# A change to a kernel

A Trainium2 kernel in Tile. Each change is traced through the code before it is run; then its result is given, and at the end why.

## The inputs

From the reference program:

~~~python
D_MODEL = 1024
BATCH = 1
SEQ = 1024
DEPTH = 2
N_MIXERS = 2
N_A_LAYERS = (DEPTH + 1) // 2
N_B_LAYERS = DEPTH // 2
CHUNK = 128
GATE_WIDTH = D_MODEL
GATE_GROUPS = 8
GATE_GROUP_DIM = GATE_WIDTH // GATE_GROUPS
WINDOW_DILATIONS = ((128, 1), (512, 4), (2048, 16))
N_DIL_GROUPS = len(WINDOW_DILATIONS)
ATT_HEADS = 8
HEAD_DIM = 64
ATT_WIDTH = ATT_HEADS * HEAD_DIM
N_BUCKETS = 32
MAX_EXACT = N_BUCKETS // 2
REL_MAX_DISTANCE = max(w for w, _ in WINDOW_DILATIONS)
D_FF = 4 * D_MODEL
EPS = 1e-6
NEG_INF = -1e30
kernel_name = "interleaved_gmlp_dilated_attention_trunk"
_drawn_inputs = setup_inputs
def setup_inputs(seed: int = 0) -> dict:
    key = jax.random.key(seed)
    ks = jax.random.split(key, 16)
    f32 = jnp.float32
    nrm = lambda k, shape, s: jax.random.normal(k, shape, f32) * s
    qkv_cols = 3 * N_DIL_GROUPS * ATT_HEADS * HEAD_DIM
    return {
        "x": jax.random.normal(ks[0], (BATCH, SEQ, D_MODEL), f32),
        "mix_norm_g": 1.0 + nrm(ks[1], (DEPTH, D_MODEL), 0.05),
        "mlp_norm_g": 1.0 + nrm(ks[2], (DEPTH, D_MODEL), 0.05),
        "final_norm_g": 1.0 + nrm(ks[3], (D_MODEL,), 0.05),
        "a_w_in": nrm(ks[4], (N_A_LAYERS, D_MODEL, 2 * GATE_WIDTH), D_MODEL ** -0.5),
        "a_ln_g": 1.0 + nrm(ks[5], (N_A_LAYERS, GATE_WIDTH), 0.05),
        "a_ln_b": nrm(ks[6], (N_A_LAYERS, GATE_WIDTH), 0.02),
        "a_w_s": nrm(ks[7], (N_A_LAYERS, GATE_GROUPS, CHUNK, CHUNK), CHUNK ** -0.5),
        "a_b_s": 1.0 + nrm(ks[8], (N_A_LAYERS, GATE_GROUPS, CHUNK), 0.1),
        "a_w_out": nrm(ks[9], (N_A_LAYERS, GATE_WIDTH, D_MODEL), GATE_WIDTH ** -0.5),
        "b_w_qkv": nrm(ks[10], (N_B_LAYERS, D_MODEL, qkv_cols), D_MODEL ** -0.5),
        "b_w_out": nrm(ks[11], (N_B_LAYERS, ATT_WIDTH, D_MODEL), ATT_WIDTH ** -0.5),
        "rel_bias": nrm(ks[12], (N_BUCKETS, N_DIL_GROUPS * ATT_HEADS), 0.5),
        "w_up": nrm(ks[13], (DEPTH, D_MODEL, D_FF), D_MODEL ** -0.5),
        "w_down": nrm(ks[14], (DEPTH, D_FF, D_MODEL), D_FF ** -0.5),
    }
def setup_inputs(seed=0):
    import zlib
    import numpy as np
    out = dict(_drawn_inputs(seed))
    spreads = {}
    factors = {'a_ln_g': 2.7, 'a_ln_b': 6.621}
    for name, (base, spread) in spreads.items():
        noise = np.random.default_rng([zlib.crc32(name.encode()), seed]).standard_normal(out[name].shape)
        drawn = base * np.exp(spread * noise) if base else spread * noise
        out[name] = __import__('jax').numpy.asarray(drawn.astype(out[name].dtype))
    for name, factor in factors.items():
        out[name] = (out[name] * factor).astype(out[name].dtype)
    return out
~~~

## The kernel

This version passes the check below. Parts that the changes do not touch are left out, as marked.

~~~python
from contextlib import ExitStack
import numpy as np
import concourse.bass as bass
import concourse.tile as tile
from concourse import mybir
from concourse._compat import with_exitstack
from concourse.masks import make_identity
F32 = mybir.dt.float32
F32R = mybir.dt.float32r
AF = mybir.ActivationFunctionType
ALU = mybir.AluOpType
PSUM = bass.MemoryType.PSUM
DRAM = bass.MemoryType.DRAM
P = 128
D = 1024
S = 1024
HALF = 512
KT = D // P
EPS = 1e-6
NEG = 1e30
BIG = 3.0e38
DIL = (1, 4, 16)
VEC = 384
def half(s):
    return slice(s * HALF, (s + 1) * HALF)
def blk(b, n=1):
    return slice(b * P, (b + n) * P)
class Event:
    def __init__(self):
        self.t = None
class Flow:
    def __init__(self):
        self.t, self.side = 0.0, []
    def add(self, gen, after=0.0):
        self.side.append([gen, (None, self.t + after)])
    def pe(self, ns):
        self.t += ns
    def ready(self, s):
        ev, at = s[1]
        if ev is None:
            return at
        return None if ev.t is None else ev.t + at
# ... lines 43 to 48 left out
    def pump(self):
        while True:
            for s in self.side:
                at = self.ready(s)
                if at is not None and at <= self.t:
                    self.step(s)
                    break
            else:
                return
    def run(self, ns):
        self.t += ns
        self.pump()
    def until(self, there):
        while not there():
            at = [a for a in (self.ready(s) for s in self.side) if a is not None]
            self.t = max(self.t, min(at))
            self.pump()
    def drain(self):
        while self.side:
            at = [a for a in (self.ready(s) for s in self.side) if a is not None]
            self.t = max(self.t, min(at))
            self.pump()
ORDER = (1, 2, 0)
COL = 0.422
# ... lines 73 to 86 stand in the diff
    psm = ctx.enter_context(tc.tile_pool(name="psm", bufs=MMB, space=PSUM))
    psa = ctx.enter_context(tc.tile_pool(name="psa", bufs=8 - MMB, space=PSUM))
# ... lines 89 to 99 stand in the diff
        def __init__(self, t):
            self.hi, self.lo = t[:, 0, :], t[:, 1, :]
        def split(self, src):
            n = src.shape[1]
            split(self.hi[:, 0:n], self.lo[:, 0:n], src)
            return self
        def both(self):
            return self.hi, self.lo
    def pair(name="y"):
        return Pair(slot((P, 2, HALF), F32R, name))
    def wpair(name="wp"):
        return Pair(wpool.tile([P, 2, HALF], F32R, tag="w", name=name))
    def raw():
        return tpool.tile([P, HALF], F32, tag="r", name="r", bufs=4)
    def load(src, t=None):
        src, n = src if isinstance(src, list) else [src], 0
        t = raw() if t is None else t
        for x in src:
            nc.sync.dma_start(t[:, n:n + x.shape[1]], x)
            n += x.shape[1]
        return t[:, 0:n]
    def mm_bank():
        return psm.tile([P, HALF], F32, tag="mm", name="mm")
    def at_bank():
        return psa.tile([P, HALF], F32, tag="at", name="at")
# ... lines 125 to 132 left out
        flow.pe(TRANSPOSE)
    vec = const.tile([P, 7, KT], F32, name="vec")
    nc.scalar.dma_start(vec, vecs)
    ident = const.tile([P, P], F32, name="ident")
    make_identity(nc, ident)
    ones = const.tile([P, P], F32, name="ones")
    nc.vector.memset(ones, 1.0)
    scalars = small.tile([P, 2], F32, name="scalars", bufs=1)
# ... lines 141 to 153 stand in the diff
    def mm(bank, w, cols, x, ks=None):
        hi, lo = w
        n = len(cols)
        for k in range(n) if ks is None else ks:
            c = cols[k]
            flow.until(lambda: len(x) > k)
            matmul(bank, hi[:, c], x[k][0], start=(k == 0), stop=False)
            matmul(bank, hi[:, c], x[k][1], start=False, stop=False)
            matmul(bank, lo[:, c], x[k][0], start=False, stop=(k == n - 1))
            flow.pump()
    KCOLS = [blk(k) for k in range(KT)]
    def rsqrt(src, scale, out=None):
        n = src.shape[1]
        sd = small.tile([P, n], F32, tag="sd", name="sd")
        nc.scalar.activation(sd, src, AF.Sqrt, bias=eps, scale=scale)
        v = small.tile([P, n], F32, tag="rv", name="rv")
        nc.vector.tensor_scalar(v, src, scale, EPS, op0=ALU.mult, op1=ALU.add)
# ... lines 171 to 178 left out
    class Square:
# ... lines 180 to 182 left out
        def add(self, k):
            sq = temp()[:, 0:self.n]
            nc.scalar.activation(sq, h[k][:, self.cols], AF.Square)
            if k == 0:
                self.acc = sq
                self.parts = [sq]
            elif k < KT - 1:
                nc.gpsimd.tensor_tensor(self.acc, self.acc, sq, op=ALU.add)
            elif self.n < HALF:
                self.parts.append(sq)
            else:
                nc.vector.tensor_tensor(self.acc, self.acc, sq, op=ALU.add)
        def rms(self, out=None):
            ps = at_bank()
# ... lines 197 to 203 left out
    class Direct(Square):
# ... lines 205 to 207 left out
        def add(self, k):
            sq = temp()[:, 0:self.n]
            nc.scalar.activation(sq, h[k][:, self.cols], AF.Square)
            self.parts.append(sq)
            if k > 1:
                self.sum(k - 2)
        def sum(self, k):
            for b, ps in enumerate(self.ps):
                matmul(ps[:, 0:1], self.parts[k][:, blk(b)], ones[:, 0:1], passes=2, start=k == 0, stop=k == KT - 1)
        def rms(self, out=None):
# ... lines 218 to 229 left out
    def normed(sq, gi, out):
# ... lines 231 to 233 left out
        for k in range(KT):
            t = temp()
            nc.vector.scalar_tensor_tensor(t, h[k][:, sq.cols], vec[:, gi, k:k + 1], pb, op0=ALU.mult, op1=ALU.mult)
            hi, lo = pair().both()
# ... lines 238 to 240 left out
    def start_norm(sq, gi):
        out = []
        flow.add(normed(sq, gi, out), LAT["sum"])
        return out
    def add_h(o, cols, ps):
        x = h[o][:, cols]
        nc.vector.tensor_tensor(x, x, ps, op=ALU.add)
    LAG = 3
    def lagged(n, load, w, cols, out, ys):
        lag = len(w)
        for s in range(2):
            b = [at_bank() if s or m >= MMB else mm_bank() for m in range(lag)]
            for k in range(len(cols)):
                for m in range(lag):
                    mm(b[m], w[m], cols, ys[s], (k,))
                    if k == len(cols) - 1:
                        out(m, s, b[m])
        for m in range(lag, n):
            both(load(m), cols, ys, lambda s, b: out(m, s, b))
    def both(w, cols, ys, out):
        for s in range(2):
            b = mm_bank()
            mm(b, w, cols, ys[s])
            out(s, b)
    SEVEN = (5, 6, 1, 7, 3, 2, 4)
    def three(bank, w, c, x, start, stop, own=slice(0, HALF), **kw):
        matmul(bank, w.hi[:, c], x.hi[:, own], start=start, stop=False, **kw)
        matmul(bank, w.hi[:, c], x.lo[:, own], start=False, stop=False, **kw)
        matmul(bank, w.lo[:, c], x.hi[:, own], start=False, stop=stop, **kw)
    def product(bank, w, xs, more=False):
        for k, x in enumerate(xs):
            three(bank, w, blk(k), x, not more and k == 0, k == len(xs) - 1, skip_group_check=True)
            flow.pump()
    class Weights:
        def __init__(self, src, own=None, place=None):
            self.own, self.place = own or raw, place or wpair
            self.w = {}
            self.r = {ij: load(src(*ij), self.own()) for ij in ((1, 0), (1, 1), (0, 0), (0, 1))}
        def __getitem__(self, p):
            return self.w[p]
        def split(self, p, src):
            self.w[p] = self.place().split(src)
        def steps(self):
            r, tt = self.r, nc.gpsimd.tensor_tensor
            self.split(4, r[1, 1])
            r3 = temp()[:, 0:r[0, 0].shape[1]]
            tt(r3, r[0, 0], r[1, 0], op=ALU.subtract)
            tt(r[1, 0], r[1, 0], r[1, 1], op=ALU.add)
            tt(r[1, 1], r[1, 0], r[0, 0], op=ALU.subtract)
            yield
            self.split(1, r[0, 0])
            tt(r[0, 0], r[0, 1], r[1, 1], op=ALU.subtract)
            yield
            for p, src in ((5, r[1, 0]), (6, r[1, 1]), (7, r3), (3, r[0, 0]), (2, r[0, 1])):
                self.split(p, src)
                yield
# ... lines 297 to 308 stand in the diff
            self.t = {1: self.blocks[0, 0], 2: self.blocks[1, 0], 3: self.blocks[1, 1], 4: [], 5: [], 6: [], 7: []}
            self.kept = []
        def first(self, sq, gi):
            r = sq.rms()
            yield LAT["rms"]
            pb = spread(r)
            for k in range(KT):
                if k < 4:
                    self.kept.append(slot((P, 2, HALF), F32, "keep"))
                y = self.kept[k % 4][:, k // 4, :]
                nc.vector.scalar_tensor_tensor(y, h[k][:, sq.cols], vec[:, gi, k:k + 1], pb, op0=ALU.mult, op1=ALU.mult)
                x = pair().split(y)
                yield LAT["tile"]
                self.blocks[k // 4, 0].append(x)
        def second(self, sq, gi):
            r = sq.rms()
            yield LAT["rms"]
# ... lines 326 to 345 left out
        def rest(self):
            for k, x in enumerate(self.kept):
                t3, t4 = x[:, 0, :], x[:, 1, :]
                if k == 3:
                    t4 = temp()
                    nc.gpsimd.tensor_copy(t4, x[:, 1, :])
                self.t[7].append(pair("t3").split(t3))
                self.t[4].append(pair("t4").split(t4))
    def start_terms(sq, s, gi, terms):
        flow.add((terms.second if s else terms.first)(sq, gi), LAT["sum"])
# ... lines 356 to 361 left out
    ys = [[], []]
    sq = [Square(half(0)), Square(half(1))]
    def load_x(s, k):
        nc.sync.dma_start(h[k][:, half(s)], xT[k * P:(k + 1) * P, half(s)])
    def scaled(s, k):
        x, g = h[k][:, half(s)], vec[:, 0, k:k + 1]
        hi, lo = pair().both()
# ... lines 369 to 372 left out
        nc.vector.scalar_tensor_tensor(lo, x, g, hi.bitcast(F32), op0=ALU.mult, op1=ALU.subtract)
# ... lines 374 to 379 left out
    def gate_weights():
        for i in range(2):
# ... lines 382 to 390 left out
            ps = at_bank()
# ... lines 392 to 398 left out
    def spatial():
        for n in range(8):
# ... lines 401 to 409 left out
            for i in range(2):
                t, hi, lo = temp(), rtemp(), rtemp()
# ... lines 412 to 416 left out
            for i in range(2):
                hi, lo = parts[i]
                ps = at_bank()
# ... lines 420 to 438 left out
    for gi, chunks in enumerate(((0, 1, 2), (3, 4, 5), (6, 7))):
        banks = {}
        for k in range(KT):
# ... lines 442 to 460 left out
            order = [(e, i, n, f) for i, n in enumerate(chunks) for f in range(2) for e in range(3)]
# ... lines 462 to 482 left out
    def u_split(s):
        out = []
        for m in range(8):
            hi, lo = pair().both()
# ... lines 487 to 491 left out
    for tiles in ((0, 1, 2), (3,), (4,), (5, 6, 7)):
        w = [weight(w_u[m]) for m in tiles]
        for s in range(2):
            for i, m in enumerate(tiles):
                b = mm_bank()
                mm(b, w[i], KCOLS, ys[s])
                flow.until(lambda: gated[4 * s + 3].t is not None)
                u_out(m, s, b)
            if tiles[-1] == 7:
                us.append(u_split(s))
    sq = [Square(half(0)), Square(half(1))]
    terms = Terms()
    for tiles in ((0, 1), (2,), (3,), (4, 5, 6, 7)):
        w = [weight(w_o[m]) for m in tiles]
        for s in range(2):
            for i, m in enumerate(tiles):
                b = mm_bank()
                mm(b, w[i], KCOLS, us[s])
                add_h(m, half(s), b)
                sq[s].add(m)
# ... lines 512 to 518 stand in the diff
            hidden[k, what] = dram.tile([P, HALF], F32, tag=f"hid{k}_{what}", name=f"hid{k}_{what}", bufs=1)
        return hidden[k, what]
    def kept(k, terms):
        for what, t in terms.items():
            nc.sync.dma_start(hidden_tile(k, what), t)
    def squared(t, src=None):
        nc.scalar.activation(t, t if src is None else src, AF.Relu)
        nc.scalar.activation(t, t, AF.Square)
    def hidden_terms(q, c11, c21, c12, c22, t2, store=True):
        t3 = spare()
        nc.vector.tensor_tensor(t3, c22, c12, op=ALU.subtract)
        nc.vector.tensor_tensor(c12, c12, c11, op=ALU.subtract)
        if store:
            kept(q, {1: c11, 3: c22, 7: t3, 5: c12})
        nc.vector.tensor_tensor(t2, c22, c12, op=ALU.subtract)
        t4 = spare()
        nc.vector.tensor_tensor(t4, c21, t2, op=ALU.subtract)
        if store:
            kept(q, {2: c21, 6: t2, 4: t4})
# ... lines 538 to 557 stand in the diff
                    squared(c[q, i, s], b)
                if s and i:
                    hidden_terms(q, c[q, 0, 0], c[q, 1, 0], c[q, 0, 1], c[q, 1, 1], c[q, 0, 0])
            if s == 0:
                w = up_weights(2)
                for _ in w.steps():
                    pass
        x.rest()
        for q in range(2, 16):
            down = Down(layer) if q == 15 else None
            wn = down.weights(0) if down else up_weights(q + 1)
            more = ahead(wn)
            more()
            d = at_bank()
            product(d, w[5], x.t[5])
            more()
            c22 = temp()
            nc.scalar.activation(c22, d, AF.Copy)
# ... lines 576 to 621 left out
    class Down:
# ... lines 623 to 640 left out
        def early(self, which):
            src = {}
            for n, p in enumerate(which):
                if n % 2 == 0:
                    two = slot((P, 2, HALF), F32, "hr")
# ... lines 646 to 651 left out
        def run(self, w):
            for t, (a, ks) in enumerate(self.todo):
                hs = {(i, s): h[a + 4 * i][:, half(s)] for i in range(2) for s in range(2)}
                wn = None
                if t < 17:
                    wn = self.weights(t + 1, **(dict(own=temp, place=pair) if t == 16 else {}))
                more = ahead(wn)
                more()
                def xs(p):
                    return [self.x[self.order[k]][p] for k in ks]
                def add(i, s, src, engine=nc.vector):
                    engine.tensor_tensor(hs[i, s], hs[i, s], src, op=ALU.add)
# ... lines 664 to 715 left out
        def close(self, last):
            for cols, after in last:
                s, n = cols.start // HALF, cols.stop - cols.start
                own = slice(cols.start - s * HALF, cols.stop - s * HALF)
                sq = (Direct if n < HALF and cols.stop == S else Square)(cols)
                for o in range(8):
                    b = mm_bank()
                    for j in range(2):
                        three(b[:, 0:n], self.we[o % 4], blk(2 * (o // 4) + j), self.xe[j, s], j == 0, j == 1, own)
                        flow.pump()
                    with tc.high_priority(offset=PRIO if isinstance(sq, Direct) else 0):
                        add_h(o, cols, b[:, 0:n])
                        sq.add(o)
                after(sq)
    tab = small.tile([33, 24], F32, name="tab", bufs=1)
    nc.vector.memset(tab[32:33, :], NEG)
    nc.scalar.dma_start(tab[0:32, :], rel)
    bvec = dram.tile([8, 3, VEC], F32, name="bvec", bufs=1)
    def bias_rows():
        for g in range(3):
            oh = temp()
            nc.scalar.dma_start(oh[0:33, 0:VEC], onehot[:, g, :])
            yield 12000
            ps = at_bank()
            matmul(ps[0:8, 0:VEC], tab[:, 8 * g:8 * g + 8], oh[0:33, 0:VEC], passes=4, start=True, stop=True)
            bv = temp()
# ... lines 742 to 754 stand in the diff
        w = 2 * P if g < 2 else P
        if g < 2:
            nc.sync.dma_start(rev.rearrange("p (a b) -> p a b", a=2),
                              bass.AP(tensor=bvec.tensor, offset=off, ap=[[1, P], [3 * VEC, 2], [1, 2 * P]]))
        else:
            nc.vector.memset(rev[:, 0:2 * P], NEG)
            for r in range(2):
                nc.sync.dma_start(
                    rev[64 * r:64 * r + 64, 0:2 * P].rearrange("p (a b) -> p a b", a=2)[:, :, 64 - 64 * r:128 - 64 * r],
                    bass.AP(tensor=bvec.tensor, offset=off + 64, ap=[[1, 64], [3 * VEC, 2], [1, 64]]))
        t = spare().rearrange("p (a b) -> p a b", a=2)
        src = rev[:, 0:2 * w]
        nc.vector.tensor_copy(t[:, :, 0:w], bass.AP(tensor=src.tensor, offset=src.offset + w - 1,
                                                    ap=[list(src.ap[0]), [w, 2], [-1, w]]))
        return t
    def permuted(t, s, g):
        d = DIL[g]
        if g == 0:
            return t[:, half(s)]
        n = HALF // d
# ... lines 775 to 799 stand in the diff
        for b in range(4):
            transpose(pt[:, blk(b)], src[:, blk(b)])
        p4 = pt.rearrange("p (b a c) -> p b a c", b=4, a=2)
        hi, lo = u.V[part][:, :, 0:4:3, :], u.V[part][:, :, 1:3, :]
        with tc.high_priority(offset=PRIO):
# ... lines 805 to 858 stand in the diff
        elif g == 1:
            keys = [(2 * j, 1), (2 * j, 2)]
        else:
            keys = [(2 * j - 1, 2) if j else (0, 1), (2 * j, 2)]
        at = [0, keys[0][1] * P]
        return keys, at, at[1] + keys[1][1] * P
    def scores(u, j):
        keys, at, width = geometry(u.g, j)
        sb = [at_bank(), at_bank()]
        for i in range(2):
            kc = blk(*keys[i])
            c = slice(at[i], at[i] + keys[i][1] * P)
            for a, b in ((0, 0), (0, 1), (1, 0)):
                for hd in range(2):
                    r = slice(64 * hd, 64 * hd + 64)
                    matmul(sb[hd][:, c], u.q[a][r, blk(2 * j + i)], u.k[b][r, kc],
                           start=(a == 0 and b == 0), stop=(a == 1))
        ps = []
        for hd in range(2):
            p = temp()
            for i in range(2):
# ... lines 880 to 883 left out
                nc.vector.tensor_tensor_reduce(out=p[:, c], in0=sb[hd][:, c], in1=bt, op0=ALU.add, op1=ALU.min,
                                               scale=1.0, scalar=BIG, accum_out=m)
# ... lines 886 to 888 left out
    def turned(u, j, ps, last=False):
        _, _, width = geometry(u.g, j)
# ... lines 891 to 900 left out
    def values(u, j, pts):
        keys, at, _ = geometry(u.g, j)
# ... lines 903 to 906 left out
        pv = at_bank()
        for hd in range(2):
            lst = list(parts.items())
            for n, (kb, cs) in enumerate(lst):
                pc, oc, w = cs[0][0], hd * 2 * P + cs[0][1], len(cs) * P
                tv, at_ = place(u.g, kb)
                va = u.V[tv][:, at_, 2 * hd:2 * hd + 2, :]
                for e in range(2):
                    matmul(pv[:, oc:oc + w], va, pts[hd][e][:, pc:pc + w], start=(hd == 0 and n == 0 and e == 0),
                           stop=(n == len(lst) - 1 and e == 1), skip_group_check=True)
        for hd in range(2):
            r, x = slice(64 * hd, 64 * hd + 64), slice(64 - 64 * hd, 128 - 64 * hd)
            o, c = u.N[r, 2 * j * P:(2 * j + 2) * P], slice(hd * 2 * P, (hd + 1) * 2 * P)
            nc.scalar.activation(o, pv[x, c], AF.Copy)
            nc.vector.tensor_tensor(o, o, pv[r, c], op=ALU.add)
    half_done = Event()
    def attention():
        seq = [(i, j) for i in range(NU) for j in range(4)]
        done = {}
        def begin(n):
# ... lines 927 to 932 stand in the diff
                flow.add(merge(u.hp, j // 2), LAT["soft"])
            if j == 3:
                u.scored.t = flow.t
                if u.g:
                    exchange(u)
            return flow.t
        yield U[0].qk, LAT["qk"]
        ts = begin(0)
        for n, (i, j) in enumerate(seq[:-4]):
            u = U[i]
            yield max(0.0, ts + LAT["soft"] - flow.t)
            ts = None
            pts = turned(u, j, done.pop(n))
            if n + 1 < len(seq):
                nu = U[seq[n + 1][0]]
                if nu.qk.t is not None and nu.qk.t + LAT["qk"] <= flow.t:
                    ts = begin(n + 1)
            yield LAT["turn"]
            yield u.v, 0
            if j == 0:
                if u.hp > 0:
                    yield merged[u.hp - 1, 1], 0
                u.N = slot(name="N")
            values(u, j, pts)
            if j == 3:
                u.pv.t = flow.t
            if u.g == 0 and j % 2:
                valued[u.hp, j // 2].t = flow.t
            if ts is None:
                yield nu.qk, LAT["qk"]
# ... lines 963 to 972 stand in the diff
            valued[u.hp, x].t = flow.t
        yield 600
        at[1] = begin(n0 + 1)
        for j in range(4):
            yield max(0.0, at[j] + LAT["soft"] - flow.t)
            yield half_done, 0
            pts[j] = turned(u, j, done.pop(n0 + j), True)
            if j < 2:
                at[j + 2] = begin(n0 + j + 2)
            if j % 2:
                flow.add(pair(j // 2), LAT["turn"] - 1000)
    ex = {}
    def exchange(u):
        g = u.g
        sc = dram.tile([S, 4], F32, tag=f"sc{g}", name=f"sc{g}")
        if g == 1:
            dst = sc.rearrange("(n q r) v -> q r n v", n=2, r=4)
            nc.sync.dma_start(dst, u.st.rearrange("p (r n) a b -> p r n (a b)", n=2))
        else:
            dst = sc.rearrange("(q b r) v -> r q b v", b=8, r=2)
# ... lines 993 to 998 left out
    def merge(hp, i):
# ... lines 1000 to 1022 left out
        def factors(g):
            fe = temp()
# ... lines 1025 to 1033 left out
        rest = None
        fe_ns = LAT["fe"] * (1.0 if hp == 3 else LAT["fex"])
        for g in (1, 2):
            fe = factors(g)
            yield fe_ns
            pb = spread_factors(fe)
            t = temp()
            nc.vector.tensor_tensor(own(t, g), permuted(us_[g].N, i, g), own(pb, g), op=ALU.mult)
            if rest is None:
                rest = t
            else:
                nc.vector.tensor_tensor(rest, rest, t, op=ALU.add)
        fe = factors(0)
        yield fe_ns
        yield valued[hp, i], 0
        N = us_[0].N[:, half(i)]
        pb = spread_factors(fe)
        with tc.high_priority(offset=PRIO):
# ... lines 1052 to 1119 stand in the diff
        for k in {0: (1, 3, 5), 512: (0, 4), 768: (0,)}[sq.cols.start]:
            far[k] = temp().rearrange("p (k t) -> p k t", k=n)
            for i in range(n):
                nc.scalar.activation(far[k][:, i, :], h[k + i][:, sq.cols], AF.Copy, scale=vec[:, 4, k + i:k + i + 1])
        r = sq.rms()
        yield LAT["rms"]
        pb = spread(r)
        out = outT.rearrange("(k p) t -> p k t", p=P)
        pc = spare()[:, 0:sq.n] if far else None
        if far:
            nc.scalar.activation(pc, pb[:, 0:sq.n], AF.Copy)
        for k in range(0, KT, n):
            t = far[k] if k in far else temp().rearrange("p (k t) -> p k t", k=n)
            for i in range(n):
                if k in far:
                    nc.gpsimd.tensor_tensor(t[:, i, :], t[:, i, :], pc, op=ALU.mult)
                else:
                    nc.vector.scalar_tensor_tensor(t[:, i, :], h[k + i][:, sq.cols], vec[:, 4, k + i:k + i + 1],
                                                   pb[:, 0:sq.n], op0=ALU.mult, op1=ALU.mult)
# ... lines 1139 to 1161 left out
def kernel(**inputs):
# ... lines 1163 to 1167 left out
    qkv = a["b_w_qkv"][0].reshape(D, 3, 3, 4, P).transpose(0, 3, 2, 1, 4).reshape(D, 36 * P)
    up = a["w_up"].reshape(2, 2, 4, P, 2, 16, P).transpose(0, 5, 4, 1, 3, 2, 6).reshape(2, 16, 2, 2, P, HALF)
    dn = a["w_down"].reshape(2, 2, 16, P, 2, 4, P).transpose(0, 5, 4, 1, 3, 2, 6)
    arrays = {
        "xT": a["x"][0].T,
        "w_u": _stationary(w_in[:, :D]),
        "w_v": w_in[:, D:].reshape(KT, P, D),
        "w_o": _stationary(a["a_w_out"][0]),
        "w_s": a["a_w_s"][0].transpose(2, 0, 1),
        "b_s": a["a_b_s"][0].reshape(1, D),
        "w_qkv": _stationary(qkv),
        "w_bo": a["b_w_out"][0].reshape(4, P, D),
        "rel": a["rel_bias"],
        "w_up": up,
        "w_dn": dn[..., 0:15, :].reshape(2, 4, 2, 2, P, 15 * P),
        "w_dl": dn[..., 15, :].transpose(0, 1, 4, 2, 3, 5).reshape(2, 4, P, HALF),
        "vecs": np.stack([col(a["mix_norm_g"][0]), col(a["mlp_norm_g"][0]), col(a["mix_norm_g"][1]),
                          col(a["mlp_norm_g"][1]), col(a["final_norm_g"]), col(a["a_ln_g"][0]),
# ... lines 1186 to 1192 stand in the diff
        maps[f"in_{name}"] = v
        args.append(nc.dram_tensor(f"in_{name}", v.shape, mybir.dt.from_np(v.dtype), kind="ExternalInput").ap())
    args.append(nc.dram_tensor("outT", (D, S), F32, kind="ExternalOutput").ap())
    with tile.TileContext(nc) as tc:
        trunk(tc, *args)
    r = run_bass_kernel_spmd(nc, [maps], core_ids=[0])
    return np.ascontiguousarray(r.results[0]["outT"].T).reshape(1, S, D)
~~~

## The check

Each version is built for the chip and then run in the instruction-level simulator with its race detector on. The run must end, and the outputs must be finite and agree with the reference within bounds. A version can fail by a data race, a semaphore race, a deadlock, NaN or inf, wrong values, a read of memory that it has not written, or a refusal by the build. The simulator fills memory that was never written with NaN and refuses most reads of bytes that still belong to an earlier tile. Tile gives a tile its slot at its first write; tiles of one tag take their slots in the order in which the code first writes them, while other ready work may be reordered; a deadlock over slots is found when the kernel is built. The race detector takes semaphore waits and drains, with what follows from them, as order. Queue order serves between TensorE's matmuls and transposes, except in the row-tile case below; on another engine it does not order a compute instruction's write after an earlier compute instruction's read, whatever the distance. It also counts as data races, when nothing orders them, two engines on one PSUM bank and 32-partition quadrant, reads included; two matmuls from different row tiles of one tiling mode into one bank and quadrant; and two Pool instructions in which different Q7 cores both read or both write the same 16 partitions, the cores being counted from each operand's start partition. A wait on an engine's compute instruction covers its earlier compute instructions. Most reads of SBUF or PSUM bytes last written under another tensor's name are refused, padding included.

## Change 1, to the kernel above

~~~diff
--- before.py
+++ after.py
@@ -73,14 +73,15 @@
 TRANSPOSE = 115.0
 PRIO = 60
 MMB = 3
-LAT = dict(sum=2600.0, rms=2600.0, tile=1600.0, gate=8500.0, soft=4200.0, turn=3800.0, fe=1300.0, v=2000.0, qk=2700.0, merge=2600.0, out=700.0, fex=3.0, ve=1600.0)
+NT = 11
+LAT = dict(sum=2600.0, rms=2600.0, tile=1600.0, gate=8500.0, soft=4200.0, turn=3800.0, fe=1300.0, v=2000.0, qk=2700.0, merge=2600.0, out=700.0, fex=3.0, ve=1600.0, load=3000.0)
 @with_exitstack
 def trunk(ctx: ExitStack, tc: tile.TileContext, xT, w_u, w_v, w_o, w_s, b_s, w_qkv, w_bo, rel,
           w_up, w_dn, w_dl, vecs, onehot, outT):
     nc = tc.nc
     flow = Flow()
     const = ctx.enter_context(tc.tile_pool(name="const", bufs=1))
-    slots = ctx.enter_context(tc.tile_pool(name="slots", bufs=28))
+    slots = ctx.enter_context(tc.tile_pool(name="slots", bufs=38))
     wpool = ctx.enter_context(tc.tile_pool(name="wpool", bufs=8))
     tpool = ctx.enter_context(tc.tile_pool(name="tpool", bufs=8))
     small = ctx.enter_context(tc.tile_pool(name="small", bufs=4))
@@ -89,11 +90,11 @@
     dram = ctx.enter_context(tc.tile_pool(name="dram", bufs=2, space=DRAM))
     ctx.enter_context(tc.manual_schedule(engines={mybir.EngineType.PE}))
     def temp():
-        return tpool.tile([P, HALF], F32, tag="t", name="t")
+        return tpool.tile([P, HALF], F32, tag="t", name="t", bufs=NT)
     def spare():
         return tpool.tile([P, HALF], F32, tag="b", name="b", bufs=2)
     def rtemp():
-        return tpool.tile([P, HALF], F32R, tag="t", name="tr")
+        return tpool.tile([P, HALF], F32R, tag="t", name="tr", bufs=NT)
     def slot(shape=(P, S), dtype=F32, name="s"):
         return slots.tile(list(shape), dtype, tag="s", name=name)
     class Pair:
@@ -141,13 +142,13 @@
     eps, warm = scalars[:, 0:1], scalars[:, 1:2]
     nc.vector.memset(eps, EPS)
     nc.scalar.activation(warm, eps, AF.Copy)
-    h = [const.tile([P, S], F32, name=f"h{k}") for k in range(KT)]
+    h = [slot(name=f"h{k}") for k in range(KT)]
     def split(hi, lo, src):
         nc.scalar.activation(hi, src, AF.Copy)
         nc.vector.tensor_tensor(lo, src, hi.bitcast(F32), op=ALU.subtract)
-    def weight(src):
-        lo = wpool.tile([P, D], F32R, tag="w", name="wlo")
-        hi = wpool.tile([P, D], F32R, tag="w", name="whi")
+    def weight(src, place=None):
+        place = place or (lambda name: wpool.tile([P, D], F32R, tag="w", name=name))
+        lo, hi = place("wlo"), place("whi")
         for i in range(2):
             split(hi[:, half(i)], lo[:, half(i)], load(src[:, half(i)]))
         return hi, lo
@@ -297,12 +298,22 @@
     def ahead(w):
         it = w.steps() if w else iter(())
         return lambda: next(it, None)
-    def plain(layer, q):
+    def plain(src):
         w = {}
         for j in range(2):
             for i in range(2):
-                w[i, j] = wpair().split(load(w_up[layer, q, i, j]))
+                w[i, j] = wpair().split(load(src(i, j)))
         return w
+    def up(layer, q):
+        return lambda i, j: w_up[layer, q, i, j]
+    def classical(x, first, s, banks):
+        order = [(j, k) for j in range(2) for k in range(4)] if s == 0 else [(j, k) for k in range(4) for j in range(2)]
+        for n, (j, k) in enumerate(order):
+            xs = x.blocks[j, s]
+            flow.until(lambda: len(xs) > k)
+            for t, b in enumerate(banks):
+                three(b, first[t // 2][t % 2, j], blk(k), xs[k], n == 0, n == 7)
+                flow.pump()
     class Terms:
         def __init__(self):
             self.blocks = {(j, s): [] for j in range(2) for s in range(2)}
@@ -512,7 +523,7 @@
             if tiles[-1] == 7:
                 start_terms(sq[s], s, 1, terms)
                 if s == 0:
-                    first = [plain(0, q) for q in range(2)]
+                    first = [plain(up(0, q)) for q in range(2)]
     hidden = {}
     def hidden_tile(k, what):
         if (k, what) not in hidden:
@@ -538,20 +549,14 @@
         return {1: c11, 3: c22, 7: t3, 5: c12, 2: c21, 6: t2, 4: t4}
     def mlp(layer, x, first, last):
         def up_weights(q):
-            return Weights(lambda i, j: w_up[layer, q, i, j])
+            return Weights(up(layer, q))
         tiles = [(q, i) for q in range(2) for i in range(2)]
         c = {}
         for s in range(2):
             banks = [at_bank() if (n < 2) == (s == 1) else mm_bank() for n in range(4)]
             if s == 0:
                 banks = [mm_bank() if n < 3 else at_bank() for n in range(4)]
-            order = [(j, k) for j in range(2) for k in range(4)] if s == 0 else [(j, k) for k in range(4) for j in range(2)]
-            for n, (j, k) in enumerate(order):
-                xs = x.blocks[j, s]
-                flow.until(lambda: len(xs) > k)
-                for b, (q, i) in zip(banks, tiles):
-                    three(b, first[q][i, j], blk(k), xs[k], n == 0, n == 7)
-                    flow.pump()
+            classical(x, first, s, banks)
             for b, (q, i) in zip(banks, tiles):
                 c[q, i, s] = temp()
                 with tc.high_priority(offset=PRIO):
@@ -742,13 +747,20 @@
             nc.vector.tensor_copy(bv[0:8, 0:VEC], ps[0:8, 0:VEC])
             nc.sync.dma_start(bvec[:, g, :], bv[0:8, 0:VEC])
     flow.add(bias_rows())
-    nxt, firsts = [], []
+    units = [(hp, g) for hp in range(4) for g in ORDER]
+    NU = len(units)
+    def qkv(*tiles):
+        at = [3 * (units[i][0] * 3 + units[i][1]) + m for i, m in tiles]
+        return lambda i, j: w_qkv[at[i]][:, half(j)]
+    xa = Terms()
+    firsts = []
     def begin_attention(sq):
-        if not nxt:
-            firsts.extend(weight(w_qkv[3 * ORDER[0] + m]) for m in range(LAG))
-        nxt.append(start_norm(sq, 2))
+        if not firsts:
+            firsts.extend(plain(qkv(*t)) for t in (((0, 0), (0, 1)), ((0, 2), (1, 2))))
+            start_terms(sq, 0, 2, xa)
+        else:
+            start_terms(sq, 1, 2, xa)
     mlp(0, terms, first, [(half(s), begin_attention) for s in range(2)])
-    ys = nxt
     def bias_tile(hp, g):
         off = bvec.offset + (2 * hp * 3 + g) * VEC
         rev = temp()
@@ -775,25 +787,28 @@
         return t.rearrange("p (r q) -> p q r", r=d)[:, s * n:(s + 1) * n, :]
     def own(t, g):
         return t if g == 0 else t.rearrange("p (q r) -> p q r", r=DIL[g])
-    units = [(hp, g) for hp in range(4) for g in ORDER]
-    NU = len(units)
     class Unit:
         pass
     U = []
     for hp, g in units:
         u = Unit()
         u.hp, u.g = hp, g
-        u.qk, u.scored, u.v_first, u.v, u.pv = Event(), Event(), Event(), Event(), Event()
+        u.qk, u.scored, u.v, u.pv = Event(), Event(), Event(), Event()
+        u.V, u.left, u.vt, u.tiles, u.out = None, 2, {}, {}, 0
         U.append(u)
     merged = {(hp, i): Event() for hp in range(4) for i in range(2)}
     valued = {(hp, i): Event() for hp in range(4) for i in range(2)}
-    projected = {(hp, i): Event() for hp in range(4) for i in range(2)}
     def place(g, kb):
         return (kb % 2, kb // 2) if g == 1 else (kb // 4, kb % 4)
-    def v_side(i, src, part):
+    def v_side(i, src, part, kept):
         u = U[i]
         if i > 0:
             yield U[i - 1].pv, 0
+        if kept:
+            t = temp()
+            nc.sync.dma_start(t, src)
+            src = t
+            yield LAT["load"]
         if u.V is None:
             u.V = [slot((P, 4, 4, 64), F32R, "V") for _ in range(2)]
         pt = at_bank()
@@ -805,54 +820,95 @@
             nc.scalar.activation(hi, p4, AF.Copy)
             nc.vector.tensor_tensor(lo, p4, hi.bitcast(F32), op=ALU.subtract)
         u.left -= 1
-        first = u.left == 1
         yield LAT["v"]
-        (u.v_first if first else u.v).t = flow.t
-    def unit_qkv(i):
+        if u.left == 0 and u.v.t is None:
+            u.v.t = flow.t
+    def put(dst, a, b):
+        if b is None:
+            nc.scalar.activation(dst, a, AF.Copy)
+        else:
+            nc.vector.tensor_tensor(dst, a, b, op=ALU.add)
+    def out_v(i, s, a, b, kept):
         u = U[i]
-        g = u.g
-        u.V, u.left = None, 2
-        u.bias = bias_tile(u.hp, g)
-        load = lambda m: weight(w_qkv[3 * (u.hp * 3 + g) + m])
-        qk, vt = {}, {}
-        def out(m, s, ps):
-            src = own(ps, g)
-            if i == NU - 1 and m == 2 and s == 0:
-                half_done.t = flow.t
-            if m == 2:
-                if g < 2:
-                    t = temp()
-                    dst = t if g == 0 else t.rearrange("p (r q) -> p q r", r=4)
-                    with tc.high_priority(offset=PRIO):
-                        nc.scalar.activation(dst, src, AF.Copy)
-                    flow.add(v_side(i, t, s), LAT["ve"])
-                else:
-                    for e in range(2):
-                        if s == 0:
-                            vt[e] = temp()
-                        nc.scalar.activation(vt[e].rearrange("p (r q) -> p q r", r=8)[:, 32 * s:32 * s + 32, :],
-                                             src[:, :, 8 * e:8 * e + 8], AF.Copy)
-                        if s == 1:
-                            flow.add(v_side(i, vt[e], e), LAT["ve"])
-                return
-            if s == 0:
-                if m == 1 and i > 0:
-                    flow.until(lambda: U[i - 1].scored.t is not None)
-                qk[m] = [slot((P, S), F32R, f"{'qk'[m]}{e}") for e in range(2)]
-            hi, lo = qk[m]
-            hi, lo = permuted(hi, s, g), permuted(lo, s, g)
-            sc = -0.125 if m == 0 else 1.0
-            with tc.high_priority(offset=PRIO):
-                nc.scalar.activation(hi, src, AF.Copy, scale=sc)
-                nc.vector.scalar_tensor_tensor(lo, src, sc, hi.bitcast(F32), op0=ALU.mult, op1=ALU.subtract)
-            if m == 1 and s == 1:
-                u.q, u.k = qk[0], qk[1]
-                u.qk.t = flow.t
-        if i == 0:
-            lagged(3, load, firsts, KCOLS, out, ys)
+        ready = []
+        with tc.high_priority(offset=PRIO):
+            if u.g < 2:
+                t = temp()
+                put(t if u.g == 0 else t.rearrange("p (r q) -> p q r", r=4), own(a, u.g),
+                    None if b is None else own(b, u.g))
+                ready.append((s, t))
+            else:
+                for e in range(2):
+                    if e not in u.vt:
+                        u.vt[e] = temp()
+                    c = slice(8 * e, 8 * e + 8)
+                    put(u.vt[e].rearrange("p (r q) -> p q r", r=8)[:, 32 * s:32 * s + 32, :], own(a, 2)[:, :, c],
+                        None if b is None else own(b, 2)[:, :, c])
+                u.out += 1
+                if u.out == 2:
+                    ready = [(e, u.vt.pop(e)) for e in range(2)]
+        for part, t in ready:
+            if kept:
+                d = dram.tile([P, HALF], F32, tag=f"v{i}_{part}", name=f"v{i}_{part}", bufs=1)
+                nc.sync.dma_start(d, t)
+                t = d
+            flow.add(v_side(i, t, part, kept), LAT["ve"])
+    def out_qk(i, m, s, a, b, over):
+        u = U[i]
+        if m not in u.tiles:
+            u.tiles[m] = [slot((P, S), F32R, f"{'qk'[m]}{e}") for e in range(2)]
+        hi, lo = (permuted(t, s, u.g) for t in u.tiles[m])
+        sc = -0.125 if m == 0 else 1.0
+        with tc.high_priority(offset=PRIO):
+            if b is not None:
+                t = a if over else temp()
+                nc.vector.tensor_tensor(t, a, b, op=ALU.add)
+                a = t
+            a = own(a, u.g)
+            nc.scalar.activation(hi, a, AF.Copy, scale=sc)
+            nc.vector.scalar_tensor_tensor(lo, a, sc, hi.bitcast(F32), op0=ALU.mult, op1=ALU.subtract)
+        u.out_qk = getattr(u, "out_qk", 0) + 1
+        if u.out_qk == 4:
+            u.q, u.k = u.tiles[0], u.tiles[1]
+            u.qk.t = flow.t
+    def out(tile, s, a, b=None, over=False):
+        i, m = tile
+        if m == 2:
+            out_v(i, s, a, b, i % 2 == 1)
         else:
-            for m in range(3):
-                both(load(m), KCOLS, ys, lambda s, b: out(m, s, b))
+            out_qk(i, m, s, a, b, over)
+    def seven(w, x, more, ready, put_out):
+        a = mm_bank()
+        product(a, w[1], x.t[1])
+        more()
+        u = temp()
+        with tc.high_priority(offset=PRIO):
+            nc.scalar.activation(u, a, AF.Copy)
+        b = mm_bank()
+        product(b, w[6], x.t[6])
+        more()
+        with tc.high_priority(offset=PRIO):
+            nc.vector.tensor_tensor(u, u, b, op=ALU.add)
+        d = mm_bank()
+        product(d, w[5], x.t[5])
+        more()
+        c22 = temp()
+        with tc.high_priority(offset=PRIO):
+            nc.vector.tensor_tensor(c22, u, d, op=ALU.add)
+        e = mm_bank()
+        product(e, w[7], x.t[7])
+        more()
+        ready()
+        put_out(1, 1, c22, e, True)
+        product(d, w[3], x.t[3], True)
+        more()
+        put_out(0, 1, u, d)
+        product(a, w[2], x.t[2], True)
+        more()
+        put_out(0, 0, a)
+        product(e, w[4], x.t[4], True)
+        more()
+        put_out(1, 0, u, e, True)
     def geometry(g, j):
         if g == 2:
             keys = [(2 * j, 1), (2 * j + 1, 1)]
@@ -927,6 +983,7 @@
             i, j = seq[n]
             u = U[i]
             if j == 0:
+                u.bias = bias_tile(u.hp, u.g)
                 u.st = small.tile([P, 8, 2, 2], F32, tag=f"st{u.g}", name=f"st{u.g}", bufs=2)
             done[n] = scores(u, j)
             if u.g == 0 and j % 2:
@@ -963,10 +1020,8 @@
                 ts = begin(n + 1)
         u, n0, pts, at = U[-1], len(seq) - 4, {}, {0: ts}
         def pair(x):
-            yield (u.v if x else u.v_first), 0
+            yield u.v, 0
             if x == 0:
-                for s in range(2):
-                    split_N(2, s)
                 u.N = slot(name="N")
             for j in (2 * x, 2 * x + 1):
                 values(u, j, pts[j])
@@ -1052,68 +1107,114 @@
             nc.vector.tensor_tensor(N, N, pb, op=ALU.mult)
             nc.vector.tensor_tensor(N, N, rest, op=ALU.add)
         yield LAT["sum"]
-        if hp != 2:
-            if hp < 3:
-                if (hp, i) != (0, 0):
-                    yield projected[hp + i - 1, 1 - i], 0
-                split_N(hp, i)
-                flow.add(project_side(hp, i), 1600)
-            else:
-                split_N(hp, i)
+        if hp < 3:
+            if i == 0:
+                kept_N[hp] = dram.tile([P, S], F32, tag=f"N{hp}", name=f"N{hp}", bufs=1)
+            nc.sync.dma_start(kept_N[hp][:, half(i)], N)
+        else:
+            split_N(hp, i, N)
         merged[hp, i].t = flow.t
     outs = {}
-    def split_N(hp, i):
+    kept_N = {}
+    def split_N(hp, i, N):
         hi, lo = pair("o").both()
-        N = [u for u in U if u.hp == hp and u.g == 0][0].N
-        split(hi, lo, N[:, half(i)])
+        split(hi, lo, N)
         outs[hp, i] = (hi, lo)
     wbo = {}
     def proj_load(hp):
         if hp not in wbo:
-            wbo[hp] = weight(w_bo[hp])
+            wbo[hp] = weight(w_bo[hp], lambda name: slot(dtype=F32R, name=name))
     def proj_mm(hp, i, m, b, start, stop):
         proj_load(hp)
         w, x = wbo[hp], outs[hp, i]
         matmul(b, w[0][:, blk(m)], x[0], start=start, stop=False)
         matmul(b, w[0][:, blk(m)], x[1], start=False, stop=False)
         matmul(b, w[1][:, blk(m)], x[0], start=False, stop=stop)
-    def project_side(hp, i):
+    def project_three(i, m, b, start, stop):
+        for hp in range(3):
+            proj_mm(hp, i, m, b, start and hp == 0, stop and hp == 2)
+            flow.pump()
+    three_done = Event()
+    def ahead_of_last():
+        for hp in range(3):
+            N = slot(name="N")
+            nc.sync.dma_start(N, kept_N[hp])
+            for i in range(2):
+                split_N(hp, i, N[:, half(i)])
+        for hp in range(3):
+            proj_load(hp)
+        yield 4000
         for m in range(8):
             b = mm_bank()
-            proj_mm(hp, i, m, b, True, True)
-            add_h(m, half(i), b)
-            yield 900
-        projected[hp, i].t = flow.t
-        if i == 1:
-            del wbo[hp]
-    for i in range(NU):
-        if i == 0:
-            flow.add(attention())
-        unit_qkv(i)
+            for hp in range(3):
+                proj_mm(hp, 0, m, b, hp == 0, hp == 2)
+            add_h(m, half(0), b)
+            yield 0
+        three_done.t = flow.t
+    quads = []
+    for i in range(1, NU):
+        quads.append(((i, 0), (i, 1)))
+        if i % 2 == 0:
+            quads.append(((i, 2), (i + 1, 2)))
+    flow.add(attention())
+    for s in range(2):
+        banks = [at_bank() if (n < 2) == (s == 1) else mm_bank() for n in range(4)]
+        if s == 0:
+            banks = [mm_bank() if n < 3 else at_bank() for n in range(4)]
+        classical(xa, firsts, s, banks)
+        for b, tile in zip(banks, ((0, 0), (0, 1), (0, 2), (1, 2))):
+            out(tile, s, b)
+        if s == 0:
+            w = Weights(qkv(*quads[0]))
+            for _ in w.steps():
+                pass
+    xa.rest()
+    hd = [dram.tile([P, S], F32, tag=f"hd{k}", name=f"hd{k}", bufs=1) for k in range(KT)]
+    for k in range(KT):
+        nc.sync.dma_start(hd[k], h[k])
+    for n, two in enumerate(quads):
+        wn = Weights(qkv(*quads[n + 1])) if n + 1 < len(quads) else None
+        more = ahead(wn)
+        more()
+        def ready():
+            i, m = two[0]
+            if m < 2:
+                flow.until(lambda: U[i - 1].scored.t is not None)
+        seven(w, xa, more, ready, lambda i, *x: out(two[i], *x))
+        w = wn
+    half_done.t = flow.t
+    for k in range(KT):
+        h[k] = slot(name=f"h{k}")
+        nc.sync.dma_start(h[k], hd[k])
+    flow.until(lambda: merged[2, 1].t is not None)
+    flow.add(ahead_of_last())
     sq = [Square(half(0)), Square(half(1))]
     terms = Terms()
     for i in range(2):
-        flow.until(lambda: (2, i) in outs)
-        banks = [mm_bank() for _ in range(MMB)]
-        for m in range(MMB):
-            proj_mm(2, i, m, banks[m], True, False)
-            flow.pump()
+        banks = []
         if i == 0:
-            first = [plain(1, 0)]
+            flow.until(lambda: three_done.t is not None)
+        else:
+            banks = [mm_bank() for _ in range(MMB)]
+            for m in range(MMB):
+                project_three(i, m, banks[m], True, False)
+        if i == 0:
+            first = [plain(up(1, 0))]
         proj_load(3)
         flow.until(lambda: (3, i) in outs)
         for m in range(8):
-            if m < MMB:
+            if m < len(banks):
                 b = banks[m]
             else:
                 b = mm_bank()
-                proj_mm(2, i, m, b, True, False)
-            proj_mm(3, i, m, b, False, True)
+                if i == 1:
+                    project_three(i, m, b, True, False)
+            proj_mm(3, i, m, b, i == 0, True)
             add_h(m, half(i), b)
             sq[i].add(m)
             flow.pump()
         start_terms(sq[i], i, 3, terms)
-    first.append(plain(1, 1))
+    first.append(plain(up(1, 1)))
     quarter = lambda i: slice(i * 256, (i + 1) * 256)
     def final(sq):
         n, far = HALF // sq.n, {}
@@ -1186,7 +1287,7 @@
                           col(a["a_ln_b"][0])], axis=1),
         "onehot": _onehot(),
     }
-    nc = bacc.Bacc("TRN2", target_bir_lowering=False, num_devices=1)
+    nc = bacc.Bacc("TRN2", target_bir_lowering=False, num_devices=1, dynamic_dma_scratch_size=1024)
     maps, args = {}, []
     for name, v in arrays.items():
         v = np.ascontiguousarray(v)
~~~

### Trace

1. The hunks, in order.
- Constants: `NT = 11`, a `load` latency, `slots` from 28 to 38, tag `t` from 8 to 11.
- `h` moves from `const` to tag `s`; `weight` takes a `place`.
- `plain` takes a source function; `up` and `classical` are factored out of `mlp`.
- `begin_attention` builds `firsts` (8 pairs, tag `w`) and `Terms` `xa`.
- `Unit`, `v_side`, `out_v`, `out_qk` and `seven` replace `unit_qkv`; V of odd units goes through DRAM.
- `u.bias` moves into `begin`; the tail waits on `u.v`.
- `merge` stores N in `kept_N`; `ahead_of_last` projects later; `h` goes to `hd` and back.
- The DMA scratch is set to 1024.

2. Space, in bytes per partition. Before: slots 28×4096 = 114688, `h` 32768, `w` 32768, `t` 16384, `b` 4096, `r` 8192, together 208896. The Trainium skill gives 224 KiB less a 16 KiB scratch, about 208 KiB, so all other tiles fit in about 3,900. After: 155648 + 32768 + 22528 + 4096 + 8192 = 223232. If the argument sets that carveout to 1024 bytes, the limit is about 228,200 and about 5,000 remain for the same small tiles. Every printed DMA is issued by sync or scalar, so none shown needs the Pool rings. It closes with 1 KiB or more to spare.

3. Layer 0 and slots. `Terms` holds 16 block pairs, 4 `keep`, and by the lists 4 each of t5 and t6: 28. That agrees with the old 28 and with the `if k == 3` copy in `rest`. The fill of t5 and t6 is left out. With 8 for `h` the sum is 36 of 38.

4. Does the start of attention deadlock? Before `xa.rest()`, `h` 8 + 28 = 36. `out((0,0),0,b)` takes two slots for q (38), and `out((0,1),0,b)` needs two more for k. At s=1 the fourth bank reuses an mm bank, perhaps the one that k's output still has to read. So `blocks[0,1][0]` cannot be counted on to be released first. But the later `nc.sync.dma_start(hd[k], h[k])` needs no slot of tag `s`, only the last add to `h` and a DRAM tile of its own tag. Only PE is scheduled manually, so these stores may go ahead of the blocked write. The last readers of `h` in `second` precede them, and then eight slots come free. The suspicion closes on those stores.

5. V of unit 0 takes 2 slots, and `rest` takes 8 against 4 `keep` and 4 `blocks[0,1]` released. With `h` gone: 28 + 4 + 2 = 34.

6. Middle trips of `quads`. The seven terms hold 28 throughout. `ready` waits for `U[i - 1].scored` before any q or k of unit i is written, so 4 are live. `v_side` waits for `U[i - 1].pv`, so V is 2. N is at most 3, since `yield merged[u.hp - 1, 1], 0` precedes the next head pair's first N. Total 37 of 38.

7. Flow order. Quads run (1 qk), (2 qk), (2 v, 3 v), (3 qk), (4 qk), (4 v, 5 v), ... , (10 qk), (10 v, 11 v), (11 qk). For i=1, U[0].scored needs V of 0, from `classical`. For i=2, U[1].scored needs V of 1, also from there. For i=4, V of 3 was put out two quads before. For i=11, V of 10 was put out just before. No wait lacks its setter, and `half_done.t` is set after the last quad.

8. `seven` and PSUM. a, b, d fill the three mm banks; b ends with `tensor_tensor(u, u, b)`, and e takes its place. a, d and e stay, and `product(..., True)` adds without a start. The Trainium skill says that reads by Vector or Scalar leave the written bits alone and that a matmul without the first flag adds where the bit is set; no other group opens in those banks meanwhile. The values are P1+P2, u+P5+P3, u+P7+P4 and u+P5+P7, with u = P1+P6. These fit the form in `hidden_terms`, where t4 = c21 − t2 gives P4 a plus sign.

9. Operands. `put` and `out_qk` read at most one PSUM tensor: u or c22 lies in SBUF, the other in PSUM. With `over`, the write is in place over the same elements, and u is overwritten only at its last use, `put_out(1, 0, u, e, True)`. Nothing on Pool touches PSUM.

10. Weight slots. `firsts` fills 8; the seven pairs of `quads[0]` follow as those are freed. Then 7 + 1: `more()` splits w4 into the eighth slot, and each further split follows a product that frees one. Eight `more` calls cover the seven splits. The projection weights now take tag `s`, so they do not compete with the `w` tag.

11. Temps. `seven` adds u, c22 and the r3 of the next weights: three, matching 8 to 11. Attention may hold 2 p and 4 turned tiles, and an even unit's V 2: 11 in all. Merge tiles could add to that. However, a quad's products put roughly eighteen microseconds between the `scored` wait of the qk quad and the following V tiles, by when the earlier unit's `pv` is normally emitted. The bodies of `turned` and `merge` are partly left out, so the bound is not exact; no certain cycle shows.

12. Who wrote what is read. `d` is stored from a full t; for g=2 both 32-wide parts of `vt[e]` are written before `u.out == 2`. `kept_N[hp]` gets half 0 and half 1, and `flow.until(lambda: merged[2, 1].t is not None)` precedes the loads. `hd[k]` is written whole and loaded whole under the new `h[k]` name. These DRAM copies are pool tiles, so Tile orders store and load; the DMA page's rule of waiting for the first completion is met by its semaphores.

13. Indices. `plain(qkv(...))` reads `w_qkv[at[i]][:, half(j)]`, four K blocks of 128, which is what `blk(k)` selects. The loop variable `tile` hides the module only inside `trunk`, where no printed body line uses the module.

14. Projection. For i=0, `three_done` precedes `proj_mm(3, 0, m, b, True, True)`. For i=1, `project_three` starts on hp 0, and hp 3 adds and stops. Three mm banks are held while `(3, 1)` is awaited, and the remaining flow uses `at`. Slots at `i == 1`, once attention has ended: h 8, wbo 8, o 4, terms 12: 32. The second terms come after the projections release theirs, giving 36 again.

15. Weighing. No certain fault was found. The riskiest new access is the first write of unit 0's k tiles beyond 38 slots, closed by the `hd` stores that can be scheduled earlier. What remains is the tight `t` tag, whose deciding lines are partly unseen. The forecast is a pass, with a slot deadlock as the main alternative.

Verdict before the run: it passes the check (chance of passing: 72 in 100).

### Result

The version passed the check.

## Why change 1 passed

A near version deadlocked:

~~~text
DeadlockException: Deadlock detected!
Tile wp_14469 (needed by I-14472, InstActivation from kernel.py::147) is waiting for a slot of tag 'w' of pool 'wpool' (bufs=8); all of that tag's slots are held by whi_14072, whi_14082, whi_14092, wlo_14071, wlo_14081, wlo_14091, wp_14459, wp_14464.
Tile r_14803 (needed by I-14804, InstDMACopy from kernel.py::119) is waiting for a slot of tag 'r' (without tag= or offset=, a tile's tag is its name) of pool 'tpool' (bufs=4); all of that tag's slots are held by r_14470, r_14475, r_14481, r_14485.
If the tiles on a line above must be live at the same time, raise bufs= for their tag or give some of them another tag.
[cut]
~~~

From that version to this one:

~~~diff
--- before.py
+++ after.py
@@ -147,7 +147,7 @@
         nc.scalar.activation(hi, src, AF.Copy)
         nc.vector.tensor_tensor(lo, src, hi.bitcast(F32), op=ALU.subtract)
-    def weight(src):
-        lo = wpool.tile([P, D], F32R, tag="w", name="wlo")
-        hi = wpool.tile([P, D], F32R, tag="w", name="whi")
+    def weight(src, place=None):
+        place = place or (lambda name: wpool.tile([P, D], F32R, tag="w", name=name))
+        lo, hi = place("wlo"), place("whi")
         for i in range(2):
             split(hi[:, half(i)], lo[:, half(i)], load(src[:, half(i)]))
@@ -1124,5 +1124,5 @@
     def proj_load(hp):
         if hp not in wbo:
-            wbo[hp] = weight(w_bo[hp])
+            wbo[hp] = weight(w_bo[hp], lambda name: slot(dtype=F32R, name=name))
     def proj_mm(hp, i, m, b, start, stop):
         proj_load(hp)
~~~

The easiest place to break was the end of attention. `ahead_of_last` loads the output weights of head pairs 0 to 2, a `wlo` and a `whi` each. All six tiles stay live until `project_three` for `i == 1`.

Between those uses the code writes `plain(up(1, 0))`, four pairs of tag `w`, and then the tiles of `proj_load(3)`. With everything on tag `w` that is 6 + 4 + 2 = 12 tiles for `bufs=8`.

The near version's message shows this: three `wlo`, three `whi` and two `wp` hold all eight slots, and the third pair, `wp_14469`, waits. The cycle is likely this: `proj_load(3)` queues behind the `plain` pairs, the `i == 0` matmuls on head pair 3 need it, and the manually ordered PE reaches the `i == 1` reads, which would free the six, only after them. The full `r` tag is likely a consequence, its four loads waiting to be split.

`wbo[hp] = weight(w_bo[hp], lambda name: slot(dtype=F32R, name=name))` prevents it. The eight projection tiles go to tag `s`, where at `i == 1` `h` 8, projection weights 8, `o` 4 and terms 12 make 32 of 38. Tag `w` then carries four pairs and later four more. The rule, that a tag's tiles take slots in the code's order, comes from the check's text; the message supplies the holders.

On a chip. No chip run of this version is shown, and a pass in the simulator leaves that open.

The trace in hindsight. Step 10 decided it, in its last sentence: the projection weights "do not compete with the `w` tag". Step 14 supplied the matching count, 32 of 38 on tag `s`. Neither counted the 12 tiles that tag `w` would otherwise have had to serve, and step 15 ranked the first k tiles of unit 0 as the riskiest place instead. The list in step 11 is short: it leaves out the tile that `out_qk` takes at `t = a if over else temp()` and the `rev` of `bias_tile`.

Step 2 guessed what the scratch argument does. Steps 3, 4 and 11 rested on left-out lines: the fill of t5 and t6, the body of `second`, and `turned` and `merge`; step 11 also estimated timing. The pass settles that the space fits, that the wait for k slots ends, and that eleven `t` tiles suffice; that the early `h` stores are what ends that wait stays inferred.

To carry over. When weights are kept live across two later passes, count every tile of their tag first written between the first and last use, in code order, against `bufs`. Where they move to another tag, recount that tag at the same moment.
